# A change to a kernel

A Trainium2 kernel in raw Bass. Each change is traced through the code before it is run; then its result is given, and at the end why.

## The inputs

From the reference program:

~~~python
D_MODEL = 1024
BATCH = 1
SEQ = 1024
DEPTH = 2
QBLOCK = 128
WINDOW = 128
EPS = 1e-6
ROPE_THETA = 10000.0
MLA_HEADS = D_MODEL // 128
MLA_Q_RANK = D_MODEL // 4
MLA_KV_RANK = D_MODEL // 8
MLA_NOPE = 64
MLA_ROPE = 32
MLA_V = 64
SWA_HEADS = D_MODEL // 128
SWA_KV_HEADS = SWA_HEADS // 4
SWA_HEAD_DIM = 64
FOX_HEADS = D_MODEL // 64
FOX_HEAD_DIM = 64
FOX_WIDTH = FOX_HEADS * FOX_HEAD_DIM
FORGET_BIAS_INIT = 2.0
EVEN_WIDTH = MLA_HEADS * MLA_V + SWA_HEADS * SWA_HEAD_DIM
EVEN_SPLITS = (MLA_Q_RANK, MLA_KV_RANK, MLA_ROPE, SWA_HEADS * SWA_HEAD_DIM,
               SWA_KV_HEADS * SWA_HEAD_DIM, SWA_KV_HEADS * SWA_HEAD_DIM, EVEN_WIDTH)
ODD_SPLITS = (FOX_WIDTH, FOX_WIDTH, FOX_WIDTH, FOX_HEADS, FOX_WIDTH)
N_EVEN = (DEPTH + 1) // 2
N_ODD = DEPTH // 2
DEPTH_2 = 1
MIX_WIDTH = D_MODEL
MLSTM_WIDTH = D_MODEL // 2
MLSTM_HEADS = 4
MLSTM_HEAD_DIM = MLSTM_WIDTH // MLSTM_HEADS
CHUNK = 64
CONV_WIDTH = 4
POOL_WIDTH = MIX_WIDTH - MLSTM_WIDTH
MEM_LEN = 256
def setup_inputs(seed=0):
    out = dict(first_inputs(seed))
    for name, value in second_inputs(seed + 1).items():
        if name != "x":
            out[name + "_2"] = value
    return out
def setup_inputs(seed=0):
    import zlib
    import numpy as np
    out = dict(_drawn_inputs(seed))
    spreads = {}
    factors = {'e_g_in': 3.056,
     'e_g_q_a': 8.0,
     'e_g_kv_a': 8.0,
     'e_sinks': 36.514,
     'b_i_2': 64.0,
     'head_norm_g_2': 4.912,
     'router_bias_2': 2.912,
     'ln_moe_b_2': 2.853,
     'o_g_in': 8.0,
     'o_b_f': 5.364,
     'pool_scale_2': 3.677}
    for name, (base, spread) in spreads.items():
        noise = np.random.default_rng([zlib.crc32(name.encode()), seed]).standard_normal(out[name].shape)
        drawn = base * np.exp(spread * noise) if base else spread * noise
        out[name] = __import__('jax').numpy.asarray(drawn.astype(out[name].dtype))
    for name, factor in factors.items():
        out[name] = (out[name] * factor).astype(out[name].dtype)
    return out
~~~

## The kernel

This version passes the check below. Parts that the changes do not touch are left out, as marked.

~~~python
from contextlib import ExitStack
import concourse.bass as bass
from concourse import mybir
F32 = mybir.dt.float32
BF16 = mybir.dt.bfloat16
I32 = mybir.dt.int32
U32 = mybir.dt.uint32
ALU = mybir.AluOpType
ACT = mybir.ActivationFunctionType
AXX = mybir.AxisListType.X
MUL, ADD, SUB, MAX, MIN = ALU.mult, ALU.add, ALU.subtract, ALU.max, ALU.min
S = 1024
# ... lines 13 to 72 left out
def program(nc, x, positions, e_g_in, e_w_in, e_g_q_a, e_w_q_up, e_g_kv_a, e_w_kv_up, e_sinks, e_w_out,
# ... lines 74 to 78 left out
    with ctx:
# ... lines 80 to 247 left out
            V.wait_ge(d_pos, 16)
            vs(vec.tensor_copy(posf, posi[:, :]))
            vs.done()
            for t in range(NT):
                vs(vec.tensor_scalar(ang3[:, t, :], CST[:, C_IF:C_IF + 16], posf[:, t:t + 1], None, MUL))
            vs.done()
            vs(vec.tensor_scalar(kk, ang, 1.0 / TWO_PI, MAGIC, MUL, ADD))
        def dve_angles_2():
            vs.done()
            vs(vec.tensor_scalar(kk, kk, MAGIC, None, SUB))
            for c in (C1, C2, C3):
                vs.done()
                vs(vec.scalar_tensor_tensor(ang, kk, -c, ang, MUL, ADD))
            vs.done()
            vs(vec.tensor_scalar(sa, ang, -3.1415925, 3.1415925, MAX, MIN))
            vs(vec.tensor_scalar(kk, ang, PI / 2, None, ADD))
            vs.done()
            vs(vec.tensor_scalar(ang, kk, PI, -TWO_PI, ALU.is_gt, MUL))
            vs.done()
            vs(vec.tensor_tensor(kk, kk, ang, ADD))
            vs.done()
            vec.tensor_scalar(kk, kk, -3.1415925, 3.1415925, MAX, MIN).then_inc(angles_done.sem, 1)
        def dve_sines():
            V.wait_ge(sin_done, 1)
            vs(vec.tensor_scalar(sinT[:, :, 0:16], sinT[:, :, 16:32], -1.0, None, MUL))
            vs.done()
        def act_tables():
            C.wait_ge(angles_done, 1)
            act.activation(sinT[:, :, 16:32], tiled(sa, 8), ACT.Sin)
            act.activation(cosT[:, :, 0:16], tiled(kk, 8), ACT.Sin)
            act.activation(cosT[:, :, 16:32], tiled(kk, 8), ACT.Sin).then_inc(sin_done.sem, 1)
        def turn_tile(src, n, b4=4, b5=5):
            for half in range(2):
                view = bank(b4 if half == 0 else b5)
                for j in range(4):
                    k = 4 * half + j
                    m = tr(view[:, 128 * j:128 * j + 128], src[:, 128 * k:128 * k + 128])
                m.then_inc(n.sem, 1)
        def rope(dst, src, tmp, t, heads):
            co = cosT[:, t:t + 1, :].to_broadcast([128, heads, 32])
            s0 = sinT[:, t:t + 1, 0:16].to_broadcast([128, heads, 16])
            s1 = sinT[:, t:t + 1, 16:32].to_broadcast([128, heads, 16])
            vs(vec.tensor_tensor(tmp[:, :, 0:16], src[:, :, 16:32], s0, MUL))
            vs(vec.tensor_tensor(tmp[:, :, 16:32], src[:, :, 0:16], s1, MUL))
            vs(vec.tensor_tensor(dst, src, co, MUL))
            vs.done()
            return vec.tensor_tensor(dst, dst, tmp, ADD)
        def pe_entry():
            P.wait_ge(d_c, 16)
            P.wait_ge(const_done, 3)
            for i in range(NT + 2):
                if i < NT:
                    P.wait_ge(xn_done, i + 1)
                    P.wait_ge(ht_a, i)
                    P.wait_ge(ht_v, i)
                    turn_tile(XN[i % 2], x_turned)
                if 1 <= i <= NT:
                    t = i - 1
                    if t == 0:
                        landed(P, "latents")
                    P.wait_ge(ht_a, t + 1)
                    P.wait_ge(ht_v, t + 1)
                    P.wait_ge(lat_normed, t - 1)
                    for k in range(NK):
                        m = mm(bank(6 + t % 2)[:, 0:416], HT[:, k, 128 * t:128 * t + 128], wA[:, k, :], k == 0, k == 7)
                    m.then_inc(lat_proj.sem, 1)
                if i >= 2:
                    t = i - 2
                    P.wait_ge(lat_normed, t + 1)
                    P.wait_ge(lat_out, t - 1)
                    tb, cn = bank(t % 2), CN[t % 2]
                    for j in range(3):
                        tr(tb[:, 128 * j:128 * j + 128], cn[:, 128 * j:128 * j + 128])
                    tr(tb[0:32, 384:512], cn[:, 384:416]).then_inc(lat_turned.sem, 1)
        def act_entry_squares(t):
            C.wait_ge(d_x[t % 3], 16 * (t // 3 + 1))
            C.wait_ge(x_turned, 2 * t - 2)
            act.activation(XN[t % 2], XB[t % 3], ACT.Square, scale=1.0 / 32.0,
                           accum_out=ent[t % 3][:, 0:1]).then_inc(sq_done.sem, 1)
        def act_entry():
# ... lines 328 to 335 stand in the diff
                    C.wait_ge(lat_turned, t - 1)
                    lb, cn, s = bank(6 + t % 2), CN[t % 2], an2[t % 3]
                    act.activation(cn[:, 0:256], lb[:, 0:256], ACT.Square, scale=1.0 / 16.0, accum_out=s[:, 0:1])
                    act.activation(cn[:, 256:384], lb[:, 256:384], ACT.Square, scale=128.0 ** -0.5,
                                   accum_out=s[:, 1:2]).then_inc(lat_sq.sem, 1)
# ... lines 341 to 346 stand in the diff
            V.wait_ge(sq_done, t + 1)
            vec.tensor_scalar(ent[t % 3][:, 1:2], ent[t % 3][:, 0:1], EPS, None, ADD).then_inc(eps_done.sem, 1)
        def dve_entry_norm(t):
            V.wait_ge(pow_done, t + 1)
            vec.scalar_tensor_tensor(XN[t % 2], XB[t % 3], ent[t % 3][:, 2:3], GN, MUL, MUL).then_inc(xn_done.sem, 1)
        def dve_entry():
            dve_constants()
            dve_entry_variance(0)
# ... lines 355 to 365 stand in the diff
                    vec.tensor_scalar(s[:, 2:4], s[:, 0:2], EPS, None, ADD).then_inc(lat_eps.sem, 1)
                if i < NT:
                    V.wait_ge(x_turned, 2 * i + 2)
                    vec.tensor_copy(HT[:, 4:8, 128 * i:128 * i + 128], tiled(bank(5), 4)).then_inc(ht_v.sem, 1)
                if i >= 3:
                    t = i - 3
                    tb = bank(t % 2)
                    V.wait_ge(lat_turned, t + 1)
                    vec.tensor_copy(OT[:, 6:8, 128 * t:128 * t + 128], tiled(tb[:, 0:256], 2))
                    vec.tensor_copy(CKVT[:, 128 * t:128 * t + 128], tb[:, 256:384])
# ... lines 376 to 391 stand in the diff
            G.wait_ge(const_done, 1)
            G.wait_ge(eps_done, 1)
            root(ent[0][:, 2:3], ent[0][:, 1:2]).then_inc(pow_done.sem, 1)
            for i in range(NT + 2):
                if i < NT - 1:
                    s = ent[(i + 1) % 3]
                    G.wait_ge(eps_done, i + 2)
                    root(s[:, 2:3], s[:, 1:2]).then_inc(pow_done.sem, 1)
                if i >= 2:
                    s = an2[(i - 2) % 3]
                    G.wait_ge(lat_eps, i - 1)
                    root(s[:, 4:6], s[:, 2:4]).then_inc(lat_root.sem, 1)
        QT8 = tiled(scr(0, 8192), 8)
        KA = [scr(32 + 4 * i, 1024) for i in range(4)]
        QTOK = [scr(48, 1024), scr(52, 1024)]
        q_proj, v_out, q_roped = event("q_projected"), event("q_and_v_out"), event("q_roped")
        q_turned, qt_a, qt_v = event("q_turned"), event("q_turned_by_act"), event("q_turned_by_dve")
        kpe_done = event("k_rope_copied")
        for e in (q_proj, v_out, q_roped, qt_a, qt_v):
            e.block(NT)
        q_turned.block(2 * NT)
        kpe_done.block(4)
        queries_over = over(v_out, qt_a, qt_v, kpe_done, q_turned)
        def pe_queries():
            meet(P, entry_over)
            landed(P, "up")
            for i in range(NT + 1):
                if i < NT:
                    P.wait_ge(v_out, i - 1)
                    sb, gb = bank(2 * (i % 2), 2), bank(6 + i % 2)
                    for n in range(2):
                        for k in range(2):
                            mm(sb[:, 512 * n:512 * n + 384], CQT[:, k, 128 * i:128 * i + 128],
                               wqk[:, k, 384 * n:384 * n + 384], k == 0, k == 1)
                    mm(gb, CKVT[:, 128 * i:128 * i + 128], wkv[:, 512:1024], True, True).then_inc(q_proj.sem, 1)
                if i == NT:
                    P.wait_ge(v_out, NT)
                    for j in range(4):
                        pe_mla_first(j)
                if i >= 1:
                    t = i - 1
                    P.wait_ge(q_roped, t + 1)
                    P.wait_ge(qt_a, t)
                    P.wait_ge(qt_v, t)
                    for half in range(2):
                        tb = bank(4 + half)
                        for j in range(4):
                            h = 4 * half + j
                            m = tr(tb[0:96, 128 * j:128 * j + 128], QTOK[t % 2][:, 96 * h:96 * h + 96])
                        m.then_inc(q_turned.sem, 1)
        def act_queries():
            meet(C, entry_over)
            for i in range(NT + 1):
                if i < NT:
                    C.wait_ge(q_proj, i + 1)
                    C.wait_ge(q_turned, 2 * i - 2)
                    sb, gb, qt = bank(2 * (i % 2), 2), bank(6 + i % 2), QTOK[i % 2]
                    for n in range(2):
                        act.activation(qt[:, 384 * n:384 * n + 384], sb[:, 512 * n:512 * n + 384], ACT.Copy, scale=MSC)
                    act.activation(VM[:, i, :], gb, ACT.Copy, scale=0.5).then_inc(v_out.sem, 1)
                if i >= 1:
                    t = i - 1
                    C.wait_ge(q_turned, 2 * t + 1)
                    act.activation(QT8[0:96, 0:4, 128 * t:128 * t + 128], tiled(bank(4)[0:96, :], 4),
                                   ACT.Copy).then_inc(qt_a.sem, 1)
        def dve_queries():
            meet(V, entry_over)
            for i in range(NT + 1):
                if i < NT:
                    V.wait_ge(v_out, i + 1)
                    q3 = tiled(QTOK[i % 2][:, 0:768], 8)[:, :, 64:96]
                    tmp = tiled(QTOK[i % 2][:, 768:1024], 8)
                    co = cosT[:, i:i + 1, :].to_broadcast([128, 8, 32])
                    s0 = sinT[:, i:i + 1, 0:16].to_broadcast([128, 8, 16])
                    s1 = sinT[:, i:i + 1, 16:32].to_broadcast([128, 8, 16])
                    vs(vec.tensor_tensor(tmp[:, :, 0:16], q3[:, :, 16:32], s0, MUL))
                    vs(vec.tensor_tensor(tmp[:, :, 16:32], q3[:, :, 0:16], s1, MUL))
                    vs.done()
                    vs(vec.tensor_tensor(q3, q3, co, MUL))
                    vs.done()
# ... lines 472 to 931 left out
        def pe_out(st, w, names, before, more=None, ahead=None):
# ... lines 933 to 1861 left out
        def dve_out_ln(st, before, xb, gains, stored, per=16):
# ... lines 1863 to 1885 left out
        def act_out_ln(st, before, ahead=None):
# ... lines 1887 to 2711 left out
~~~

## The check

Each version is built for the chip and then run in the instruction-level simulator with its race detector on. The run must end, and the outputs must be finite and agree with the reference within bounds. A version can fail by a data race, a semaphore race, a deadlock, NaN or inf, wrong values, a read of memory that it has not written, or a refusal by the build. The simulator fills memory that was never written with NaN and refuses most reads of bytes that still belong to an earlier tile.

## Change 1, to the kernel above

~~~diff
--- before.py
+++ after.py
@@ -328,8 +328,6 @@
             act_entry_squares(0)
             act_entry_squares(1)
             for i in range(NT + 2):
-                if i == 2:
-                    act_tables()
                 if i >= 2:
                     t = i - 2
                     C.wait_ge(lat_proj, t + 1)
@@ -341,6 +339,8 @@
                 if i < NT:
                     C.wait_ge(x_turned, 2 * i + 1)
                     act.activation(HT[:, 0:4, 128 * i:128 * i + 128], tiled(bank(4), 4), ACT.Copy).then_inc(ht_a.sem, 1)
+                if i == 2:
+                    act_tables()
                 if 1 <= i < NT - 1:
                     act_entry_squares(i + 1)
         def dve_entry_variance(t):
@@ -355,11 +355,12 @@
             V.wait_ge(d_ge, 16)
             dve_entry_norm(0)
             for i in range(NT + 3):
+                if i == 2:
+                    dve_angles_2()
                 if i < NT - 1:
                     dve_entry_variance(i + 1)
                 if i == 2:
                     V.wait_ge(d_g, 48)
-                    dve_sines()
                 if 2 <= i <= NT + 1:
                     s = an2[(i - 2) % 3]
                     V.wait_ge(lat_sq, i - 1)
@@ -376,16 +377,16 @@
                     vec.tensor_copy(KPT[:, 128 * t:128 * t + 128], tb[0:32, 384:512]).then_inc(lat_out.sem, 1)
                 if i < NT - 1:
                     dve_entry_norm(i + 1)
-                if i == 0:
+                if i == 1:
                     dve_angles_1()
-                if i == 1:
-                    dve_angles_2()
                 if 2 <= i <= NT + 1:
                     t = i - 2
                     lb, cn, s = bank(6 + t % 2), CN[t % 2], an2[t % 3]
                     V.wait_ge(lat_root, t + 1)
                     vec.scalar_tensor_tensor(cn[:, 0:256], lb[:, 0:256], s[:, 4:5], gq, MUL, MUL)
                     vec.scalar_tensor_tensor(cn[:, 256:384], lb[:, 256:384], s[:, 5:6], gkv, MUL, MUL)
+                    if i == 2:
+                        dve_sines()
                     rope(tiled(cn[:, 384:416], 1), tiled(lb[:, 384:416], 1), tiled(cn[:, 416:448], 1), t,
                          1).then_inc(lat_normed.sem, 1)
         def pool_entry():
~~~

### Trace

1. The diff, hunk by hunk.
- ACT: `act_tables()` (wait `angles_done`, reads `sa`/`kk`, writes `sinT`/`cosT`, raises `sin_done`) moves at i=2 from before the latent squares to after the `HT` copy, still before `act_entry_squares(3)`.
- DVE: `dve_angles_2()` moves from the end of i=1 to the start of i=2; `dve_sines()` leaves the place after `V.wait_ge(d_g, 48)`.
- DVE: `dve_angles_1()` moves from i=0 to i=1; `dve_sines()` now sits before the first `rope`.

2. Can ACT and DVE block each other at i=2? ACT does `C.wait_ge(lat_proj, 1)`, squares into `CN[0]`, raises `lat_sq` to 1, waits `x_turned` 5, copies bank 4, then waits `angles_done` 1. DVE starts i=2 with `dve_angles_2`, which waits only on its own `vs` count and ends in `.then_inc(angles_done.sem, 1)`. Only then comes `dve_entry_variance(3)` with `V.wait_ge(sq_done, 4)`. `sq_done` 4 comes from `act_entry_squares(3)`, after `act_tables` on ACT. Since angles precede variance(3), no cycle exists there; the opposite order would have hung.

3. Do ACT's earlier waits at i=2 need DVE's i=2? `lat_proj` 1 comes from PE at i=1, needing `ht_a` 1 and `ht_v` 1, both from trip 0. `x_turned` 5 needs PE trip 2: `xn_done` 3 (norm(2), DVE trip 1), `ht_a` 2 and `ht_v` 2 (trip 1). None depends on DVE trip 2. At trip 1, `dve_angles_1` waits `d_pos` 16, a DMA wait, after norm(2).

4. The rest of DVE trip 2: `lat_sq` 1 is already raised; `lat_eps` goes to 1; `x_turned` 6 follows from PE trip 2. `dve_entry_norm(3)` waits `pow_done` 4. Pool trip 2 waits `eps_done` 4 (variance(3), done), then `lat_eps` 1, and raises `lat_root`. DVE passes `lat_root` 1, writes `cn`, and waits `sin_done` 1, whose producer was released by `angles_done`. `lat_normed` 1 then frees PE. Trip 3 onward holds none of the moved calls, and trip NT+2 is unchanged.

5. Are the tables ready before use? `sinT` upper half is written by ACT; `dve_sines` waits `sin_done` 1, writes `sinT[:, :, 0:16]` and ends with `vs.done()`. The next instructions are the `rope` reads of `s0`, `s1` and `co`. `sin_done` sits on the last of three Sin activations; the Trainium skill calls ScalarE's queue strict FIFO, and that increment is unmoved. Apart from `dve_sines` itself, which reads the upper half of `sinT` behind its `sin_done` wait, no printed reader of the tables stands earlier than this first `rope`.

6. Does the angle chain still close its own hazards? `dve_angles_1` ends with `kk` through `vs(...)`; `dve_angles_2` opens with `vs.done()`. `sa` is counted before a later `vs.done()`, and the last `kk` raises `angles_done`. ACT therefore reads finished `sa` and `kk`. The Trainium skill says a VectorE read after write needs a semaphore; each pair retains one.

7. Does splitting the latent norm from `rope` break anything? The two `scalar_tensor_tensor` writes cover `cn` 0:384; `dve_sines` touches only `sinT`; `rope` writes 384:448. `lat_normed` rises on the last `rope` add, later on the same DVE queue than both writes, with two full `vs.done()` drains between at t=0. PSUM: DVE reads bank 6 while ACT at trip 3 reads bank 7; bank 6 passes from ACT to DVE by `lat_sq`. Banks 4 and 5 are split between ACT and DVE.

8. Does ACT lose an ordering by passing `angles_done` later? Its first write to `CN[0]` and `an2[0]` is now after `lat_proj` 1, which carries `ht_v` 1 and so everything DVE did through the trip 0 copy, constants included. If `ang`, `kk` or `sa` shared bytes with `CN[0]` or `HT`, the old order would have protected them and the new one would not. Their allocations are left out; nothing printed shows such sharing, so this remains an unproved risk.

9. Ring reuse: `act_entry_squares(3)` writes `XN[1]` and `ent[0]` after `x_turned` 4, which follows norm(1) and both turns of tile 1. That wait is untouched. All increment totals stay the same, and no operand changed.

10. Forecast: counts, cycles and table hazards close. The riskiest new access is `rope`'s first read of `sinT`, closed by `V.wait_ge(sin_done, 1)` and `vs.done()` directly ahead of it. The remaining doubt is an unseen alias of the angle scratch. The version is expected to pass.

Verdict before the run: it passes the check (chance of passing: 85 in 100).

### Result

The version passed the check. It also gave the right result on a Trainium2 chip.

## Why change 1 passed

A near version deadlocked:

~~~text
DeadlockException: Deadlock detected!
simulate(): machine quiescent with 47 timeline(s) still parked — deadlock:
  core 0 I-11829: parked on SemWait { wait: SyncWait { sync_type: semaphore, id: 106, ant_name: Some("squares_summed"), wait_mode: sem_ge_imm, wait_value: Some(4), wait_reg: None }, receive_overhead_ns: 7 }
  core 0 I-16601: parked on SemWait { wait: SyncWait { sync_type: semaphore, id: 107, ant_name: Some("variance"), wait_mode: sem_ge_imm, wait_value: Some(4), wait_reg: None }, receive_overhead_ns: 35 }
[cut]
~~~

From that version to this one:

~~~diff
--- before.py
+++ after.py
@@ -356,8 +356,9 @@
             dve_entry_norm(0)
             for i in range(NT + 3):
+                if i == 2:
+                    dve_angles_2()
                 if i < NT - 1:
                     dve_entry_variance(i + 1)
                 if i == 2:
-                    dve_angles_2()
                     V.wait_ge(d_g, 48)
                 if 2 <= i <= NT + 1:
~~~

The place most exposed is DVE trip 2. ACT still runs `act_tables()`, whose first line is `C.wait_ge(angles_done, 1)`, before `act_entry_squares(3)`, the instruction that lifts `sq_done` to 4. DVE's `dve_entry_variance(3)` opens with `V.wait_ge(sq_done, t + 1)`, that is 4. So `angles_done` must be raised by DVE ahead of that wait. The line that does so is `dve_angles_2()` under `if i == 2:` placed before `dve_entry_variance(i + 1)`.

The near version differs only in calling `dve_angles_2()` after the variance. There DVE waits for the fourth square, ACT waits for the angles before issuing that square, and DVE reaches the angles only after its wait. The message fits: one instruction is parked on "squares_summed" at 4, and another on "variance" at 4, likely Pool's `G.wait_ge(eps_done, i + 2)` at i=2, since `dve_entry_variance(3)` never raised `eps_done`. The `angles_done` wait is not among the printed lines, so ACT's place in the cycle is read from the code.

The tables stay ordered: `dve_sines()` waits `sin_done` 1 and ends with `vs.done()` directly before the first `rope`. The deciding rule, in-order waits forming a cycle, comes from the code.

The trace in hindsight. Step 2 decided it: it set `angles_done` ahead of `sq_done` 4 and said "the opposite order would have hung", which the near version's run shows. Steps 3 and 4 recount correctly: `x_turned` 5 and 6, `eps_done` 4, `pow_done` 4, `lat_eps` 1. Step 7 goes further than the printed code in "two full `vs.done()` drains between": `dve_sines` has one and `rope` another, but the code shows these as calls whose body is left out, so "drains" is unsupported; the printed fact is two `vs.done()` calls. Step 8 rested on left-out allocations; the passing run reported no race from sharing in the simulator, and the chip result was right, though that does not prove the layout. Its claim for `HT` is too wide: ACT's copies of trips 0 and 1 stand before `act_tables()` in both versions, so the old order held back only the copies from trip 2 on. Step 5 was limited to printed readers.

To carry over. When a wait stands ahead of an increment on one engine, check that the engine supplying that wait raises it before its own wait on the delayed increment.
